# A change to a kernel

A Trainium2 kernel in raw Bass. Each change is traced through the code before it is run; then its result is given, and at the end why.

## The inputs

From the reference program:

~~~python
D_MODEL = 2048
BATCH = 1
SEQ = 256
DEPTH = 2
HEAD_DIM = 128
A_HEADS = 6
A_HALF = HEAD_DIM // 2
A_WIDTH = A_HEADS * HEAD_DIM
B_HEADS = 6
B_WIDTH = B_HEADS * HEAD_DIM
B_Q_RANK = 512
B_KV_RANK = 256
IDX_HEADS = 16
IDX_DIM = 64
TOPK_MAX = 256
C_GROUPS = 4
C_GROUP_DIM = 128
C_WIDTH = C_GROUPS * C_GROUP_DIM
CHUNK = 128
MIX_WIDTH = A_WIDTH + B_WIDTH + C_WIDTH
IN_SIZES = (A_WIDTH, A_WIDTH, A_WIDTH, B_Q_RANK, B_KV_RANK, IDX_DIM, IDX_HEADS, C_WIDTH, C_WIDTH)
IN_COLS = sum(IN_SIZES)
MEM_LEN = 256
X_HEADS = 4
X_DIM = 128
FFN_HIDDEN = ((-(-8 * D_MODEL // 3) + 255) // 256) * 256
REL_BUCKETS = 32
REL_MAX_DIST = 128
REL_HEADS = A_HEADS + B_HEADS
Q_BLOCK = 128
EPS = 1e-6
DEPTH_2 = 1
HEAD_DIM_2 = 64
N_Q_HEADS = D_MODEL // 128
N_KV_HEADS = 4
Q_PER_KV = N_Q_HEADS // N_KV_HEADS
ATTN_W = N_Q_HEADS * HEAD_DIM_2
KV_W = N_KV_HEADS * HEAD_DIM_2
WINDOW = 128
BLOCK = 128
SSM_W = D_MODEL // 2
GROUP = 16
N_GROUPS = SSM_W // GROUP
STATE = 64
NORM_EPS = 1e-6
def setup_inputs(seed=0):
    out = dict(first_inputs(seed))
    for name, value in second_inputs(seed + 1).items():
        if name != "x":
            out[name + "_2"] = value
    return out
def setup_inputs(seed=0):
    import zlib
    import numpy as np
    out = dict(_drawn_inputs(seed))
    spreads = {}
    factors = {'c_ln_g': 2.932,
     'c_ln_b': 6.368,
     'norm_w_2': 8.0,
     'q_norm_w_2': 8.0,
     'k_norm_w_2': 8.0,
     'sinks_2': 8.0,
     'A_re_2': 64.0,
     'A_im_2': 64.0,
     'log_dt_2': 64.0,
     'B_re_2': 64.0,
     'B_im_2': 64.0,
     'C_re_2': 64.0,
     'C_im_2': 64.0,
     'b_glu_2': 53.093}
    for name, (base, spread) in spreads.items():
        noise = np.random.default_rng([zlib.crc32(name.encode()), seed]).standard_normal(out[name].shape)
        drawn = base * np.exp(spread * noise) if base else spread * noise
        out[name] = __import__('jax').numpy.asarray(drawn.astype(out[name].dtype))
    for name, factor in factors.items():
        out[name] = (out[name] * factor).astype(out[name].dtype)
    return out
~~~

## The kernel

This version passes the check below. Parts that the changes do not touch are left out, as marked.

~~~python
import math
from contextlib import ExitStack
import concourse.bass as bass
import numpy as np
from concourse import mybir
F32 = mybir.dt.float32
F32R = mybir.dt.float32r
ALU = mybir.AluOpType
ACT = mybir.ActivationFunctionType
AX = mybir.AxisListType
P = 128
D = 2048
KD = D // P
T = 256
NT = T // P
L = 2
HA, HB, HX = 6, 6, 4
# ... lines 18 to 23 left out
KU = 2
W = 512
SLOTS = 4
WSLOT = KU * W
PACKED = ("va1",)
class Group:
# ... lines 30 to 36 stand in the diff
        self.blocks = width // P
def plan(specs):
    groups, unit = {}, 0
    for n, (name, kchunks, width, form) in enumerate(specs):
        groups[name] = Group(name, kchunks, width, form, unit, n)
        unit += groups[name].units
# ... lines 43 to 54 stand in the diff
LAYER += [("gate0", KD, W, "T"), ("up0", KD, W, "T")]
for _j in range(1, NJ):
    LAYER += [(f"gate{_j}", KD, W, "T"), (f"up{_j}", KD, W, "T")]
    LAYER += [(f"down{_j - 1}_{n}", 4, W, "T") for n in range(4)]
# ... lines 59 to 65 stand in the diff
    SECOND += [(f"ga{_n}", KD, W, "T"), (f"ap{_n}", 8, W, "T")]
SECOND += [("z0", KD, W, "C"), ("z1", KD, W, "C")]
SECOND += [(f"gs{_n}", KD, W, "T") for _n in range(4)]
for _n in range(2):
# ... lines 70 to 75 stand in the diff
def numbered(names):
    assert len(names) % 2 == 0, len(names)
    return {n: i for i, n in enumerate(names)}
def woven(groups, steps):
    units = [("unit", g, n) for g in groups for n in range(g.units)]
# ... lines 81 to 87 left out
MIX_ORDER = (2, 0, 1, 3)
def mixing_steps():
    ends, at = {}, 0
# ... lines 91 to 97 stand in the diff
    steps += [(at + 0.75 * n, "ix", n // 4, n % 4) for n in range(8)]
    steps += [(at + 6 + 0.75 * n, "top", 0, n, n + 1) for n in range(TOPK // 8)]
    steps += [(at + 12 + 1.2 * n, "top", 1, n, n + 1) for n in range(TOPK // 8)]
    for tag, at, pitch, late in (("b", ends["uk1"] + 2, 2.7, (1, 2, 3, 4)),
# ... lines 102 to 104 left out
        if tag == "a":
            spaced = [(p + (name in ("aT", "aV") and k == 5), n, name, k) for p, n, name, k in spaced]
            spaced = [(max(p, ends["va1"] + 1.6) if name == "aV" else p, n, name, k) for p, n, name, k in spaced]
        steps += [(p, name, k) for p, _, name, k in sorted(spaced, key=lambda e: (e[0], e[3], e[1]))]
# ... lines 109 to 117 stand in the diff
    if step in ("aL", "aT", "aV", "bL", "bT", "bV"):
        return [f"{step}{at[0]}"]
    if step in ("wL", "wT", "wV"):
# ... lines 121 to 137 left out
NCT = 8
def second_steps():
    steps = [(1, "head_rows"), (5, "head_turns")]
# ... lines 141 to 147 stand in the diff
        at += SG[name].units
        ends[name] = at
    steps = [(ends[name] + (3 if name == "ag0" else 1), "out", name) for name in names[:-1]] + \
        sorted(steps, key=lambda step: (step[0], step[-1] if len(step) == 3 else -1))
    for n, (name, at) in enumerate((("ag0", 4.5), ("ag1", 2.5))):
        steps += [(ends[name] + at, "silu", name), (ends[name] + at + 1.5, "ag_mul", n),
                  (ends[name] + at + 2.7, "ag_high", n), (ends[name] + at + 3.9, "ag_low", n)]
# ... lines 155 to 161 stand in the diff
        scan = [(0, "inputs", c, "re"), (1, "inputs", c, "im"), (11.9, "outputs", c), (12.9, "skip", c)]
        scan += [(0.6 + 0.6 * n, "back", c, n) for n in range(6)]
# ... lines 164 to 186 left out
    def __init__(self, layer, turn=None):
        self.layer, self.turn = layer, turn
    def n(self, kind, count):
        per, step, before = COUNTS[kind] if isinstance(kind, str) else (kind, 0, 0)
        if self.layer is None:
            return count
        value = self.layer * per + (before + count)
        return value if self.turn is None or not step else self.turn * step + value
# ... lines 195 to 213 left out
def build(nc, stream, x, mem, x_cols, mem_cols, params, rows, post_g, sparams, sinks, onehot, rel, b_rows, c_pack, out,
          toep_scratch, mem_scratch, turn_scratch, map_scratch, b_scratch, u_scratch):
    ctx = ExitStack()
    with ctx:
        place = [nc.sbuf_base + (-nc.sbuf_base) % 512]
        base = place[0]
        ctx.enter_context(nc.sbuf_tensor("arena", [P, (nc.sbuf_usable_end - base) // 4 - 16], F32))
        def at_offset(name, offset, shape, dt=F32):
            return nc.alloc_sbuf_tensor_at(name, shape, dt, offset=offset)
        def sb(name, shape, dt=F32):
            here = place[0]
            place[0] += (int(np.prod(shape[1:])) * 4 + 63) // 64 * 64
            assert place[0] <= nc.sbuf_usable_end - 64, (name, place[0])
            return at_offset(name, here, shape, dt)
        raw = [sb(f"raw{s}", [P, KU, W]) for s in range(SLOTS)]
        hi = [sb(f"hi{s}", [P, KU, W], F32R) for s in range(SLOTS)]
# ... lines 230 to 237 stand in the diff
        par_at = place[0]
        par = sb("par", [P, NPC])
# ... lines 240 to 250 left out
        lg = [at_offset(f"lg{n}", gpost_at + n * 4096, [P, 4, T]) for n in range(2)]
# ... lines 252 to 258 left out
        QA = sb("QA", [P, HA, T])
# ... lines 260 to 262 left out
        kaT = sb("kaT", [P, HA, T])
# ... lines 264 to 267 left out
        ckv = sb("ckv", [P, NT, 336])
# ... lines 269 to 284 left out
        rsb = sb("rsb", [P, T])
# ... lines 286 to 306 left out
        rsb2 = at_offset("rsb2", par_at, [P, T])
        rs_wide2 = at_offset("rs_wide2", par_at + 1024, [P, NT, P])
        m_at = row_at
        uT = at_offset("uT", m_at, [P, NCT, T])
# ... lines 311 to 347 left out
        acc = [ctx.enter_context(nc.psum_tensor(f"acc{n}", [P, NT, W], F32)) for n in range(2)]
        tp = [ctx.enter_context(nc.psum_tensor(f"tp{n}", [P, 4, T], F32)) for n in range(2)]
        accC = [a[:, :, :].rearrange("p a (b t) -> p (a b) t", t=T) for a in acc]
        def sem(name):
            return ctx.enter_context(nc.semaphore(name))
        raw_loaded = [sem(f"raw_loaded{s}") for s in range(SLOTS)]
# ... lines 354 to 359 stand in the diff
        tp_read = [sem(f"tp_read{n}") for n in range(2)]
# ... lines 361 to 401 left out
        cu_scaled = sem("cu_scaled")
        cu_ready = sem("cu_ready")
# ... lines 404 to 420 left out
        gated_c = sem("gated_c")
# ... lines 422 to 451 left out
        u_scaled = sem("u_scaled")
# ... lines 453 to 456 left out
        whole = sem("whole")
# ... lines 458 to 494 left out
        def flat(tensor):
# ... lines 496 to 502 stand in the diff
            return NARROW.get(u, W) if pos.layer in range(L) else W
# ... lines 504 to 510 left out
            return tp[turn % 2]
        def after_turn(eng, pos, turn):
# ... lines 513 to 519 stand in the diff
        SCALE_A, SCALE_B = 64 ** -0.5, P ** -0.5
        TWO_PI_HI = 6.28125
# ... lines 522 to 569 left out
                sp.dma_start(out[t * P:(t + 1) * P, 3 * W:4 * W], h[:, t, 3 * W:4 * W]).then_inc(out_stored, 16)
            sp.wait_ge(out_stored, 80)
# ... lines 572 to 578 stand in the diff
                        if also_read is not None:
                            also_read()
# ... lines 581 to 585 left out
                    pe.wait_ge(split_done, pos.n("unit", g.unit + n + 1 + SLOTS))
                    for k in range(g.ku):
                        c = n * g.ku + k
                        first, final = c == 0, c == g.kchunks - 1
                        high, low = part_of(hi[s], g, k), part_of(lo[s], g, k)
                        if g.form == "T":
                            for t in range(NT):
                                o = a[:, t, 0:g.width]
                                ah, al = a_h[:, c, t * P:(t + 1) * P], a_l[:, c, t * P:(t + 1) * P]
# ... lines 595 to 600 stand in the diff
                                wh, wl = hi[s][:, k, b * P:(b + 1) * P], lo[s][:, k, b * P:(b + 1) * P]
                                nc.tensor.matmul(o, wh, a_h[:, c, :], start=first and b % 2 == 0, stop=False,
                                                 skip_group_check=True)
                                nc.tensor.matmul(o, wh, a_l[:, c, :], start=False, stop=False, skip_group_check=True)
                                last = nc.tensor.matmul(o, wl, a_h[:, c, :], start=False, stop=final,
                                                        skip_group_check=True)
                    last.then_inc(unit_used, 1)
            def first_unit(pos, g, a_h, a_l):
                s = g.unit % SLOTS
                pe.wait_ge(acc_read[g.parity], pos.n("acc", g.turn + 1))
                pe.wait_ge(hi_done, g.unit + 1)
                for c in range(g.ku):
                    for b in range(g.blocks):
                        o, wh = accC[g.parity][:, b, :], hi[s][:, c, b * P:(b + 1) * P]
                        nc.tensor.matmul(o, wh, a_h[:, c, :], start=c == 0 and b % 2 == 0, stop=False,
                                         skip_group_check=True)
                        nc.tensor.matmul(o, wh, a_l[:, c, :], start=False, stop=False, skip_group_check=True)
                pe.wait_ge(split_done, g.unit + 1 + SLOTS)
# ... lines 619 to 622 left out
                last.then_inc(unit_used, 1)
            def last_product(pos, g, a_h, a_l, also_read=None):
                early = g.units - 2
# ... lines 626 to 628 left out
                for t in range(NT):
                    for n in range(early, g.units):
                        if n == 0 and t == 0:
                            pe.wait_ge(acc_read[g.parity], pos.n("acc", g.turn + 1))
# ... lines 633 to 635 left out
                        if t == 0:
                            pe.wait_ge(split_done, pos.n("unit", g.unit + n + 1 + SLOTS))
# ... lines 638 to 644 left out
                        if t == NT - 1:
                            last.then_inc(unit_used, 1)
# ... lines 647 to 654 left out
            def norm(pos, k, tag, turns):
                def part(q, ts):
# ... lines 657 to 672 left out
            def raw_norm(pos, k, tag, turns, g):
# ... lines 674 to 687 left out
                pe.wait_ge(acc_read[g.parity], pos.n("acc", g.turn + 1))
# ... lines 689 to 724 left out
            pe.sem_inc(unit_used, SLOTS)
            pe.wait_ge(const_ready, 1)
            pos = Pos(None)
            def mem_ready(n):
                pe.wait_ge(mem_half, n + 1)
                if n == 2:
                    pe.wait_ge(start_loaded, 32)
                    pe.wait_ge(acc_read[1], 1)
# ... lines 733 to 747 left out
            for n in range(MG["mem_k1"].units):
                product(pos, MG["mem_k1"], xh, xl, only=n, quad_ready=lambda q: pe.wait_ge(mem_split, q + 1))
            product(pos, MG["mem_v1"], xh, xl)
            for layer in range(L):
                pos = Pos(layer)
                ready = raw_norm(pos, 0, "pre", LTP, LG["cq"]) if layer else given_rows(pos)
                for step, *at in MIX:
# ... lines 755 to 800 left out
                    elif step == "aL":
# ... lines 802 to 808 stand in the diff
                                half = slice(64 * m, 64 * m + 64)
# ... lines 810 to 861 left out
                branch_products(pos, 0, "wo", xh, xl, lambda q: pe.wait_ge(mix_split, pos.n(4, q + 1)))
# ... lines 863 to 865 left out
                pe.wait_ge(acc_read[free.parity], pos.n("acc", free.turn + 1))
# ... lines 867 to 877 left out
                values = acc[LG["xq"].parity]
# ... lines 879 to 936 left out
            for step, *at in SMIX:
# ... lines 938 to 983 left out
                elif step == "inputs":
                    c, part = at
# ... lines 986 to 1029 left out
            def ahead(self, pos, g, limit=LU + SLOTS):
                while self.next < min(g.end + self.LEAD, limit):
                    self.split(pos, self.next)
                    self.next += 1
            def before(self, pos, g, n, limit):
                while self.next < min(g.unit + n + 1 + self.LEAD, limit):
                    self.split(pos, self.next)
                    self.next += 1
# ... lines 1038 to 1040 left out
        def _(act):
            def split(pos, u):
                s = u % SLOTS
                act.wait_ge(raw_loaded[s], pos.n("raw", 16 * (u // SLOTS + 1)))
                act.wait_ge(unit_used, pos.n("unit", u + 1))
# ... lines 1046 to 1048 left out
            def copy_group(pos, g, out, func=ACT.Copy):
# ... lines 1050 to 1052 left out
                nc.scalar.activation(out, a, func).then_inc(acc_read[g.parity], 1)
            def scaled_group(pos, g, out, func=ACT.Copy):
                units.ahead(pos, g)
                a = see_group(act, pos, g)
# ... lines 1057 to 1062 stand in the diff
                    if branch is not None:
                        hold(act, h_quads, pos.n(24, 8 * branch + 7 + t), passed)
# ... lines 1065 to 1138 left out
            for q in range(4):
                if q:
                    units.before(pos, MG["mem_k0"], (-3, -2, -1, 1)[q], MU)
                if q == 3:
                    act.wait_ge(toep_full, 1)
                    nc.scalar.activation(toep[:, :], acc[1][0:12, 0, 0:TOEP], ACT.Copy).then_inc(toep_copied, 1)
# ... lines 1145 to 1173 left out
            for q in range(4):
# ... lines 1175 to 1177 left out
                act.wait_ge(unit_used, g.unit + 2 * q + 2 + SLOTS)
# ... lines 1179 to 1181 left out
            def mem_values(l):
# ... lines 1183 to 1189 left out
                last.then_inc(acc_read[g.parity], 1)
# ... lines 1191 to 1209 left out
            for q in range(4):
                g = MG["mem_v1"]
                units.before(pos, g, 2 * q + 1, MU + SLOTS)
                act.wait_ge(unit_used, g.unit + 2 * q + 2 + SLOTS)
# ... lines 1214 to 1224 left out
            for layer in range(L):
# ... lines 1226 to 1234 left out
                for step, *at in MIX:
                    if step == "unit":
                        units.before(pos, *at, LU + SLOTS)
                    elif step == "out":
                        name = at[0]
                        out, func = {
# ... lines 1241 to 1245 left out
                            "va0": (va[:, :, 0:W], ACT.Copy), "va1": (va[:, :, W:HA * P], ACT.Copy),
                            "cv": (cv[:, :, :], ACT.Gelu_apprx_tanh),
# ... lines 1248 to 1262 stand in the diff
                            copy_group(pos, LG[name], out, func)
# ... lines 1264 to 1321 left out
                    elif step == "mix":
                        n = at[0]
                        s = MIX_ORDER.index(n)
                        if n == 3:
                            units.before(pos, LG["wo0"], 2, LU + SLOTS)
# ... lines 1327 to 1333 stand in the diff
                raw_norm(pos, 1, "xpre", LTP, lambda c: pcol("x_pre_g", c), LG["xq"])
# ... lines 1335 to 1364 left out
                def gate(pos, j):
# ... lines 1366 to 1374 left out
                    last.then_inc(acc_read[g.parity], 1)
# ... lines 1376 to 1399 left out
                else:
                    act.dma_start(craw[:, :, :, :].rearrange("p m s w -> p (m s w)"), c_pack).then_inc(craw_loaded, 16)
                    for j in range(1, NJ):
# ... lines 1403 to 1408 left out
                        if makes:
# ... lines 1410 to 1419 left out
                            last.then_inc(whole, 1)
# ... lines 1421 to 1461 left out
            def ahead(name):
                units.ahead(pos, SG[name], SU)
            def read_out(name, out, func=ACT.Copy):
# ... lines 1465 to 1467 left out
                nc.scalar.activation(out, a[:, :, :], func).then_inc(acc_read[g.parity], 1)
            def scaled_out(name, out, func=ACT.Copy):
# ... lines 1470 to 1474 left out
                last.then_inc(acc_read[g.parity], 1)
# ... lines 1476 to 1484 left out
            def mix_high(q):
                o = see_turn(act, pos, STP[f"mix{q}"])
                nc.scalar.activation(xh[:, 4 * q:4 * q + 4, :], o[:, :, :], ACT.Copy).then_inc(mix_hi, 1)
# ... lines 1488 to 1498 left out
            for step, *at in SMIX:
                if step == "unit":
# ... lines 1501 to 1514 stand in the diff
                elif step == "silu":
# ... lines 1516 to 1573 left out
                elif step == "b_spread":
# ... lines 1575 to 1579 left out
                        last = nc.scalar.activation(wide[:, :, 64 * q:64 * q + 64], b_part[:, :, :], ACT.Copy,
                                                    scale=spar[0:96, at_:at_ + 1])
# ... lines 1582 to 1588 stand in the diff
                elif step == "u_store":
# ... lines 1590 to 1598 left out
                elif step == "ys_high":
# ... lines 1600 to 1604 left out
                    nc.scalar.activation(ysh[:, half, :], uT[:, half, :], ACT.Copy).then_inc(ys_hi, 1)
            b_glu = SC["b_glu"].start
            for n in range(2):
# ... lines 1608 to 1615 left out
                last.then_inc(acc_read[g.parity], 1)
# ... lines 1617 to 1629 left out
        def _(dve):
            def split(pos, u):
                s = u % SLOTS
                dve.wait_ge(hi_done, pos.n("unit", u + 1))
# ... lines 1634 to 1656 left out
            def branch_out(pos, k, groups, add=False):
# ... lines 1658 to 1662 left out
                for n, g in enumerate(groups):
# ... lines 1664 to 1675 left out
                    part = y[:, :, n * W:(n + 1) * W]
# ... lines 1677 to 1679 left out
                    if not add and n < 3:
                        nc.vector.tensor_tensor(part[:, 1, :], a[:, 1, :], row_gain, ALU.mult).then_inc(y_taken, 1)
                        dve.wait_ge(first_squares, pos.n(6, 3 * k + n + 1))
                        nc.vector.tensor_tensor(part[:, 0, :], a[:, 0, :], row_gain, ALU.mult)\
                          .then_inc(acc_read[g.parity], 1)
                    elif not add:
# ... lines 1686 to 1691 left out
                        nc.vector.tensor_tensor(part[:, 1, :], a[:, 1, :], row_gain, ALU.mult)\
                          .then_inc(acc_read[g.parity], 1)
                    elif n < 2:
                        nc.vector.tensor_tensor(part, part, a[:, :, :], ALU.add).then_inc(acc_read[g.parity], 1)
                        dve.wait_ge(out_squares, pos.n(15, 5 * k + n + 1))
                        nc.vector.tensor_tensor(part, part, gains(n), ALU.mult)
                    elif n == 2:
                        nc.vector.tensor_tensor(part[:, 0, :], part[:, 0, :], a[:, 0, :], ALU.add).then_inc(y_third, 1)
                        nc.vector.tensor_tensor(part[:, 1, :], part[:, 1, :], a[:, 1, :], ALU.add)\
                          .then_inc(acc_read[g.parity], 1)
                    else:
                        nc.vector.tensor_tensor(part[:, 0, :], part[:, 0, :], a[:, 0, :], ALU.add).then_inc(y_half, 1)
# ... lines 1704 to 1706 left out
                        nc.vector.tensor_tensor(part[:, 1, :], part[:, 1, :], a[:, 1, :], ALU.add).then_inc(y_half, 1)
                        dve.drain().then_inc(acc_read[g.parity], 1)
# ... lines 1709 to 1744 left out
            def maxima(k, src, heads, S, scale):
                nc.vector.tensor_reduce(mx[k % 2][:, 0:heads], src, AX.X, ALU.max)
# ... lines 1747 to 1752 stand in the diff
                dve.sem_inc(tp_read[n], 1)
# ... lines 1754 to 1768 left out
            def mem_keys(l):
                g = MG[f"mem_k{l}"]
                a = see_group(dve, pos, g)
                nc.vector.tensor_tensor(memkv[:, l, 0, :].rearrange("p (b t) -> p b t", t=T), a[:, :, :],
                                        rsb[:, :].unsqueeze(1).to_broadcast([P, 4, T]), ALU.mult)\
                  .then_inc(acc_read[g.parity], 1)
            for q in range(4):
# ... lines 1776 to 1781 left out
                if q == 0:
                    dve.wait_ge(in_roots, NT)
                    nc.vector.tensor_copy(rs_wide[:, :, :], rs.unsqueeze(2).to_broadcast([P, NT, P])).then_inc(mem_spread, 1)
                if q == 2:
                    for t in range(NT):
                        o = see_turn(dve, pos, MTP[f"rsb{t}"])
                        nc.vector.tensor_copy(rsb[:, t * P:(t + 1) * P], o[:, 0, 0:P])\
                          .then_inc(tp_read[MTP[f"rsb{t}"] % 2], 1)
# ... lines 1790 to 1853 left out
            for layer in range(L):
# ... lines 1855 to 1867 left out
                for step, *at in MIX:
# ... lines 1869 to 1874 left out
                    elif step == "rsb":
                        for t in range(NT):
                            o = see_turn(dve, pos, LTP[f"rsb{t}"])
# ... lines 1878 to 1892 stand in the diff
                            nc.vector.tensor_scalar(cq[:, t, :], cq[:, t, :], lrs[:, t:t + 1], None, ALU.mult)
                            nc.vector.tensor_scalar(ckv[:, t, 0:2 * P], ckv[:, t, 0:2 * P], lrs[:, 2 + t:3 + t], None, ALU.mult)
# ... lines 1895 to 1927 left out
                    elif step == "top":
                        i, first, final = at
# ... lines 1930 to 2028 left out
                    elif step == "c":
                        o = see_turn(dve, pos, LTP["c"])
                        for t in range(NT):
# ... lines 2032 to 2046 stand in the diff
                        if n == 3:
                            units.before(pos, LG["wo0"], 2, LU + SLOTS)
# ... lines 2049 to 2095 left out
                def across(pos, j):
                    dve.wait_ge(x_hi, pos.n("hi", HIS[f"h{j}"] + 1))
                    o = tp[LTP[f"h{j}"] % 2]
                    high, low = (h2h, h2l) if j == NJ - 1 else (hTh, hTl)
                    nc.vector.tensor_tensor(low[:, :, :], o[:, :, :], high[:, :, :].bitcast(F32), ALU.subtract)\
                      .then_inc(tp_read[LTP[f"h{j}"] % 2], 1)
                def gate(pos, j):
# ... lines 2103 to 2112 left out
                    last.then_inc(acc_read[g.parity], 1)
                    dve.drain().then_inc(gated, 1)
                def down(pos, j):
                    for n in range(4):
# ... lines 2117 to 2126 left out
                        nc.vector.tensor_tensor(y[:, :, n * W:(n + 1) * W], y[:, :, n * W:(n + 1) * W], a[:, :, :],
                                                ALU.add).then_inc(acc_read[g.parity], 1)
# ... lines 2129 to 2141 left out
                else:
                    def make_maps(part):
                        gain = [ssm[:, 1 + m, :].unsqueeze(2).to_broadcast([P, 4 * NCT, 32]) for m in range(2)]
                        first, other = ctmp[0][:, :, :], ctmp[1][:, :, :]
# ... lines 2146 to 2158 left out
                    for j in range(1, NJ):
# ... lines 2160 to 2165 left out
                        elif c < NCT:
                            units.before(pos, g, 3, LU + SLOTS)
                            dve.wait_ge(whole, c + 1)
# ... lines 2169 to 2191 left out
            def ahead(name):
                units.ahead(pos, SG[name], SU)
# ... lines 2194 to 2198 left out
            nc.vector.tensor_copy(rs_wide2[:, :, :], rs.unsqueeze(2).to_broadcast([P, NT, P])).then_inc(rs_spread, 1)
# ... lines 2200 to 2208 left out
            for t in range(NT):
                o = see_turn(dve, pos, STP[f"rsb{t}"])
                nc.vector.tensor_copy(rsb2[:, t * P:(t + 1) * P], o[:, 0, 0:P]).then_inc(tp_read[STP[f"rsb{t}"] % 2], 1)
            ahead("kv")
            after_group(dve, pos, SG["kv"])
            def by_rows(name, out):
                g = SG[name]
                a = see_group(dve, pos, g)
                return nc.vector.tensor_tensor(out, a[:, :, :], rsb2[:, :].unsqueeze(1).to_broadcast([P, 4, T]),
                                               ALU.mult).then_inc(acc_read[g.parity], 1)
            def head_rows():
# ... lines 2220 to 2222 left out
                nc.vector.tensor_reduce(qss[:, 32:40], sq.rearrange("p t (n d) -> p (t n) d", d=64), AX.X, ALU.add)\
                  .then_inc(q_squares, 1)
# ... lines 2225 to 2231 stand in the diff
                    keys = kv[:, t, 0:256].rearrange("p (g d) -> p g d", d=64)
                    roots_ = qrs[:, 32 + 4 * t:36 + 4 * t].unsqueeze(2).to_broadcast([P, 4, 64])
# ... lines 2234 to 2251 left out
            for step, *at in SMIX:
# ... lines 2253 to 2261 left out
                elif step == "w_weights":
# ... lines 2263 to 2269 left out
                    e = ze[k % 2][:, :, 0:S]
                    nc.vector.tensor_tensor(e, e, rc[k % 2].unsqueeze(2).to_broadcast([P, 4, S]), ALU.mult)\
# ... lines 2272 to 2289 stand in the diff
                          .then_inc(acc_read[g.parity], 1)
# ... lines 2291 to 2295 left out
                elif step == "ag_mul":
# ... lines 2297 to 2301 left out
                    part = attnT[:, 4 * n:4 * n + 4, :]
                    nc.vector.tensor_tensor(part, part, sg2[:, :, :], ALU.mult).then_inc(ag_mul, 1)
# ... lines 2304 to 2367 left out
            for n in range(2):
# ... lines 2369 to 2377 left out
                last.then_inc(acc_read[g.parity], 1)
# ... lines 2379 to 2391 left out
            for n in range(4):
# ... lines 2393 to 2402 left out
                part = y[:, :, n * W:(n + 1) * W]
# ... lines 2404 to 2407 left out
            for n in range(3):
# ... lines 2409 to 2411 left out
                part = h[:, :, n * W:(n + 1) * W]
# ... lines 2413 to 2416 left out
            part, a = h[:, :, 3 * W:4 * W], acc[g.parity]
# ... lines 2418 to 2421 left out
        def _(pool):
# ... lines 2423 to 2528 left out
            pool.dma_start(sink[:, :], sinks.to_broadcast([P, NQ])).then_inc(sink_loaded, 16)
# ... lines 2530 to 2546 left out
def units_of(w, group):
    w = np.asarray(w)
    k, width = w.shape
# ... lines 2550 to 2552 left out
    return out.reshape(group.units, P, KU * W)
def columns(v):
# ... lines 2555 to 2560 stand in the diff
    for n in range(3):
        blocks[f"qk{n}"] = w_in[:, n * W:(n + 1) * W]
    for name, lo_, hi_ in (("va0", 1536, 2048), ("va1", 2048, 2304), ("cq", 2304, 2816), ("ckv", 2816, 3152),
                           ("cu", 3152, 3664), ("cv", 3664, 4176)):
        blocks[name] = w_in[:, lo_:hi_]
    for tag, w in (("uq", a["b_w_uq"]), ("uk", a["b_w_uk"]), ("uv", a["b_w_uv"])):
        w = w[l].reshape(w.shape[1], -1)
# ... lines 2568 to 2573 stand in the diff
        rows = a["w_out"][l].reshape(4, D // 4, D)[list(MIX_ORDER)].reshape(D, D)
        blocks[f"wo{n}"] = rows[:, n * W:(n + 1) * W]
# ... lines 2576 to 2596 left out
def second_blocks(a):
    w_in, at, blocks = a["w_in_2"], 0, {}
    for names, width in ((["q0", "q1"], 1024), (["kv"], W), (["ag0", "ag1"], 1024), (["u0", "u1"], 1024),
                         (["z0", "z1"], 1024), ([f"ga{n}" for n in range(4)], D), ([f"gs{n}" for n in range(4)], D)):
# ... lines 2601 to 2606 stand in the diff
        blocks[f"out{n}"] = a["w_out_2"][:, cols]
        blocks[f"glu{'a' if n < 2 else 'b'}{n % 2}"] = a["w_glu_2"][:, cols]
    return blocks
def second_params(a):
    state = lambda v: np.asarray(v).reshape(32, P).T
    cols = {"norm_w": columns(a["norm_w_2"]), "mem_g": columns(a["mem_g"]), "q_w": np.tile(a["q_norm_w_2"], 2)[:, None],
# ... lines 2613 to 2615 left out
            "halves": np.tile(np.repeat(np.eye(2, dtype=np.float32), 16, axis=0), (4, 1))}
# ... lines 2617 to 2627 left out
def kernel(**inputs):
# ... lines 2629 to 2632 left out
    for l in range(L):
        blocks = layer_blocks(a, l)
# ... lines 2635 to 2666 left out
~~~

## The check

Each version is built for the chip and then run in the instruction-level simulator with its race detector on. The run must end, and the outputs must be finite and agree with the reference within bounds. A version can fail by a data race, a semaphore race, a deadlock, NaN or inf, wrong values, a read of memory that it has not written, or a refusal by the build. The simulator fills memory that was never written with NaN and refuses most reads of bytes that still belong to an earlier tile. The race detector takes semaphore waits and drains, with what follows from them, as order. Queue order serves between TensorE's matmuls and transposes, except in the row-tile case below; on another engine it does not order a compute instruction's write after an earlier compute instruction's read, whatever the distance. It also counts as data races, when nothing orders them, two engines on one PSUM bank and 32-partition quadrant, reads included; two matmuls from different row tiles of one tiling mode into one bank and quadrant; and two Pool instructions in which different Q7 cores both read or both write the same 16 partitions, the cores being counted from each operand's start partition. A wait on an engine's compute instruction covers its earlier compute instructions. Most reads of SBUF or PSUM bytes last written under another tensor's name are refused, padding included.

## Change 1, to the kernel above

~~~diff
--- before.py
+++ after.py
@@ -30,7 +30,8 @@
     def __init__(self, name, kchunks, width, form, unit, index):
         self.name, self.kchunks, self.width, self.form = name, kchunks, width, form
         self.unit, self.index = unit, index
-        self.ku = KU * W // width if name in PACKED else KU
+        self.packed = name in PACKED or form == "F"
+        self.ku = KU * W // width if self.packed else KU
         self.units = kchunks // self.ku
         self.parity, self.turn = index % 2, index // 2
         self.end = unit + self.units
@@ -43,12 +44,22 @@
     assert unit % SLOTS == 0 and len(specs) % 2 == 0
     return groups, unit
 NJ = FF // W
+def halves(specs, names):
+    for name, kchunks, width, form in specs:
+        if name in names:
+            yield from ((name + part, kchunks, width // 2, "F") for part in "ab")
+        else:
+            yield name, kchunks, width, form
+FOLDED = ("qk0", "qk1", "qk2", "cu", "u0", "u1")
+FOLDS = {name + part: 2 * n + (part == "b") for names in (FOLDED[:4], FOLDED[4:]) for n, name in enumerate(names)
+         for part in "ab"}
 START = [(f"mem_{a}{l}", KD, W, form) for l in range(L) for a, form in (("k", "C"), ("v", "T"))]
 MG, MU = plan(START)
 LAYER = [("cq", KD, W, "T"), ("ckv", KD, 336, "T"), ("qk0", KD, W, "C"), ("qi0", 4, W, "C"), ("uv1", 2, 256, "T"),
          ("qi1", 4, W, "C"), ("uv0", 2, W, "T"), ("qk1", KD, W, "C"), ("uq0", 4, W, "C"), ("uk0", 2, W, "C"),
          ("uq1", 4, 256, "C"), ("uk1", 2, 256, "C"), ("qk2", KD, W, "C"), ("va0", KD, W, "T"), ("va1", KD, 256, "T"),
          ("cv", KD, W, "T"), ("cu", KD, W, "C")]
+LAYER = list(halves(LAYER, FOLDED))
 MIXING = [name for name, *_ in LAYER]
 LAYER += [(f"wo{n}", KD, W, "T") for n in range(4)]
 LAYER += [("xq", KD, W, "C")] + [(f"xo{n}", 4, W, "T") for n in range(4)]
@@ -59,7 +70,7 @@
 LAYER += [(f"down{NJ - 1}_{n}", 4, W, "T") for n in range(4)]
 LG, LU = plan(LAYER)
 LN = len(LAYER)
-NARROW = {g.unit + n: g.width for g in LG.values() if g.name not in PACKED and g.width < W for n in range(g.units)}
+NARROW = {g.unit + n: g.width for g in LG.values() if not g.packed and g.width < W for n in range(g.units)}
 SECOND = [("q0", KD, W, "T"), ("q1", KD, W, "T"), ("kv", KD, W, "T"), ("u0", KD, W, "C"), ("u1", KD, W, "C")]
 SECOND += [("ag0", KD, W, "C"), ("ag1", KD, W, "C")]
 for _n in range(4):
@@ -70,6 +81,7 @@
     SECOND += [(f"glub{_n}", 8, W, "C"), (f"glua{_n}", 8, W, "C")]
 SECOND += [(f"sp{_n}", 8, W, "T") for _n in range(4)]
 SECOND += [(f"out{n}", KD, W, "T") for n in range(4)]
+SECOND = list(halves(SECOND, FOLDED))
 SECOND += [("end", 0, W, "T")] if len(SECOND) % 2 else []
 SG, SU = plan(SECOND)
 PAIRS = [(i, hp) for i in range(NT) for hp in range(3)]
@@ -91,7 +103,8 @@
     for name in MIXING:
         at += LG[name].units
         ends[name] = at
-    steps = [(ends[name] + (name not in ("ckv", "cu")), "out", name) for name in MIXING]
+    early = ("ckv", "cub", "qk1a", "qk1b")
+    steps = [(ends[name] + (name not in early), "out", name) for name in MIXING]
     steps += [(ends["cq"] + 2, "rs"), (ends["cq"] + 4, "rsb")]
     steps += [(ends["ckv"], "latents"), (ends["ckv"] + 3, "bq"), (ends["ckv"] + 3, "bkv")]
     at = ends["qi1"] + 2
@@ -109,9 +122,9 @@
     steps += [(ends["cv"] + 1.8, "v_stats"), (ends["cv"] + 2.9, "v_rows"), (ends["cv"] + 6, "c")]
     for t, at in enumerate((ends["va1"] + 7.7, ends["va1"] + 12.3)):
         steps += [(at, "oa_squares", t), (at + 1.6, "oa_scale", t)]
-    at = ends["cu"]
-    steps += [(at - 4, "mix", MIX_ORDER[0]), (at, "oa_across"), (at, "mix", MIX_ORDER[1]), (at, "mix", MIX_ORDER[2])]
-    steps = [step for step in steps if step[1:] != ("out", "cu")] + [(at, "out", "cu"), (at, "mix", MIX_ORDER[3])]
+    at = ends["cub"]
+    steps += [(at - 2, "mix", MIX_ORDER[0]), (at, "oa_across"), (at, "mix", MIX_ORDER[1]), (at, "mix", MIX_ORDER[2])]
+    steps = [step for step in steps if step[1:] != ("out", "cub")] + [(at, "out", "cub"), (at, "mix", MIX_ORDER[3])]
     return woven([LG[name] for name in MIXING], steps)
 MIX = mixing_steps()
 def turns_of(step, *at):
@@ -141,7 +154,8 @@
     for k in range(8):
         at = 6 + 2 * k
         steps += [(at, "wL", k), (at + 1, "wE", k), (at + 2, "w_weights", k), (at + 3, "wT", k), (at + 4, "wV", k)]
-    names = ["u0", "u1", "ag0", "ag1"] + [f"{a}{n}" for n in range(4) for a in ("ga", "ap")] + ["z0", "z1"]
+    names = ["u0a", "u0b", "u1a", "u1b", "ag0", "ag1"]
+    names += [f"{a}{n}" for n in range(4) for a in ("ga", "ap")] + ["z0", "z1"]
     names += ["gs0", "gs1", "gs2", "gs3"]
     at, ends = 0, {}
     for name in names:
@@ -155,7 +169,7 @@
     steps += [(ends[name] + 2.5, "silu", name) for name in ("z0", "z1")]
     steps += [(0, "turns", 0), (24, "stack", 0), (24.6, "turns", 1), (26, "b_spread", 0)]
     for n in range(2):
-        at = ends[f"u{n}"]
+        at = ends[f"u{n}b"]
         steps += [(at + 1.6, "u_high", n), (at + 2.6, "u_low", n), (at + (4, 6)[n], "u_store", n)]
     pitch = 12.2
     for c in range(NCT):
@@ -230,8 +244,8 @@
         lo = [sb(f"lo{s}", [P, KU, W], F32R) for s in range(SLOTS)]
         h = sb("h", [P, NT, D])
         x_at = place[0]
-        xh = sb("xh", [P, KD, T], F32R)
-        xl = sb("xl", [P, KD, T], F32R)
+        xhl = sb("xhl", [P, 2, KD, T], F32R)
+        xh, xl = xhl[:, 0, :, :], xhl[:, 1, :, :]
         y_at = place[0]
         y = sb("y", [P, NT, D])
         mixT = at_offset("mixT", y_at, [P, KD, T])
@@ -354,6 +368,7 @@
         hi_done = sem("hi_done")
         split_done = sem("split_done")
         out_first = sem("out_first")
+        fold_half = sem("fold_half")
         unit_used = sem("unit_used")
         acc_read = [sem(f"acc_read{n}") for n in range(2)]
         tp_full = sem("tp_full")
@@ -496,7 +511,7 @@
             names = " ".join("abcd"[:len(tensor.shape) - 1])
             return tensor[tuple(slice(None) for _ in tensor.shape)].rearrange(f"p {names} -> p ({names})")
         def part_of(slot, g, k):
-            if g.name in PACKED:
+            if g.packed:
                 return flat(slot)[:, k * g.width:(k + 1) * g.width]
             return slot[:, k, 0:g.width]
         def width_of(pos, u):
@@ -513,7 +528,10 @@
             eng.wait_ge(tp_read[turn % 2], pos.n("turn2", turn // 2 + 2))
         def see_group(eng, pos, g):
             eng.wait_ge(unit_used, pos.n("unit", g.end + SLOTS))
-            return (accC if g.form == "C" else acc)[g.parity]
+            return (acc if g.form == "T" else accC)[g.parity]
+        def qk_part(name):
+            first = 4 * int(name[2]) + 2 * "ab".index(name[3])
+            return (QA if first < HA else kaT)[:, first % HA:first % HA + 2, :]
         def after_group(eng, pos, g):
             eng.wait_ge(acc_read[g.parity], pos.n("acc", g.turn + 2))
         passed = sem("passed")
@@ -572,7 +590,7 @@
         @block.tensor
         def _(pe):
             def product(pos, g, a_h, a_l, only=None, quad_ready=None, unit_ready=None, also_read=None):
-                a = (accC if g.form == "C" else acc)[g.parity]
+                a = (acc if g.form == "T" else accC)[g.parity]
                 for n in range(g.units) if only is None else (only,):
                     if n == 0:
                         pe.wait_ge(acc_read[g.parity], pos.n("acc", g.turn + 1))
@@ -595,6 +613,13 @@
                                 nc.tensor.matmul(o, ah, high, start=first, stop=False)
                                 nc.tensor.matmul(o, ah, low, start=False, stop=False)
                                 last = nc.tensor.matmul(o, al, high, start=False, stop=final)
+                        elif g.form == "F":
+                            for b in range(g.blocks):
+                                wh, wl = high[:, b * P:(b + 1) * P], low[:, b * P:(b + 1) * P]
+                                nc.tensor.matmul(a[:, 2 * b:2 * b + 2, :], wh, xhl[:, :, c, :], start=first, stop=False,
+                                                 skip_group_check=True)
+                                last = nc.tensor.matmul(a[:, 2 * b, :], wl, a_h[:, c, :], start=False, stop=final,
+                                                        skip_group_check=True)
                         else:
                             for b in range(g.blocks):
                                 o = a[:, b, :]
@@ -802,7 +827,8 @@
                         k = at[0]
                         i, hp = PAIRS[k]
                         if k == 0:
-                            after_group(pe, pos, LG["qk2"])
+                            for name in ("qk2a", "qk2b"):
+                                after_group(pe, pos, LG[name])
                         o = take_turn(pe, pos, LTP[f"aL{k}"])
                         for hh in range(2):
                             for m in range(2):
@@ -1057,6 +1083,10 @@
                 for t in range(NT):
                     last = nc.scalar.activation(out[:, t, :], a[:, t, 0:g.width], func, scale=rs[:, t:t + 1])
                 last.then_inc(acc_read[g.parity], 1)
+            def fold_out(pos, g, out):
+                units.ahead(pos, g, SU if pos.layer == L else LU + SLOTS)
+                a = see_group(act, pos, g).rearrange("p (b m) t -> p b m t", m=2)
+                nc.scalar.activation(out, a[:, :, 1, :], ACT.Copy).then_inc(fold_half, 1)
             def squares_in(pos, src, branch=None):
                 for t in range(NT):
                     act.drain()
@@ -1248,15 +1278,19 @@
                         }.get(name, (None, None))
                         if name == "cq":
                             act.wait_ge(in_roots, pos.n("norm", NT))
-                        if name == "cu":
-                            units.ahead(pos, LG[name])
-                            act.drain()
-                            units.before(pos, LG["wo0"], 1, LU + SLOTS)
-                            act.wait_ge(cu_scaled, pos.n(1, 1))
-                            nc.scalar.activation(lg[0][:, :, :], lg[0][:, :, :], ACT.Gelu_apprx_tanh)\
-                              .then_inc(cu_ready, 1)
-                        elif name in ("qk0", "qk1", "qk2"):
-                            units.ahead(pos, LG[name])
+                        if name in ("cua", "cub"):
+                            halves_ = [lg[0][:, 2 * n:2 * n + 2, :] for n in range(2)]
+                            if name == "cua":
+                                fold_out(pos, LG[name], halves_[0])
+                            else:
+                                act.wait_ge(cu_scaled, pos.n(2, 1))
+                                nc.scalar.activation(halves_[0], halves_[0], ACT.Gelu_apprx_tanh).then_inc(cu_ready, 1)
+                                fold_out(pos, LG[name], halves_[1])
+                                units.before(pos, LG["wo0"], 1, LU + SLOTS)
+                                act.wait_ge(cu_scaled, pos.n(2, 2))
+                                nc.scalar.activation(halves_[1], halves_[1], ACT.Gelu_apprx_tanh).then_inc(cu_ready, 1)
+                        elif name[:2] == "qk":
+                            fold_out(pos, LG[name], qk_part(name))
                         elif name in ("cq", "ckv", "va0", "va1", "cv"):
                             scaled_group(pos, LG[name], out, func)
                         else:
@@ -1327,7 +1361,7 @@
                         act.drain()
                         if n == 3:
                             act.wait_ge(gated_c, pos.n(1, 1))
-                        act.wait_ge(unit_used, pos.n("unit", LG["cu"].unit + 2 * s + 2 + SLOTS))
+                        act.wait_ge(unit_used, pos.n("unit", LG["cub"].unit + s + 1 + SLOTS))
                         nc.scalar.activation(xh[:, 4 * s:4 * s + 4, :], mixT[:, 4 * n:4 * n + 4, :], ACT.Copy)\
                           .then_inc(mix_hi, 1)
                 squares_out(pos, 0, [LG[f"wo{n}"] for n in range(4)])
@@ -1501,14 +1535,18 @@
                     units.before(pos, *at, SU)
                 elif step == "out":
                     name = at[0]
-                    n = int(name[-1])
-                    if name in ("ga0", "ga1", "ga2", "ga3"):
+                    if name[0] == "u":
+                        n = 2 * int(name[1]) + "ab".index(name[2])
+                        fold_out(pos, SG[name], uT[:, 2 * n:2 * n + 2, :])
+                    elif name in ("ga0", "ga1", "ga2", "ga3"):
+                        n = int(name[-1])
                         if n:
                             after_group(act, pos, SG[f"ap{n - 1}"])
                         else:
                             act.wait_ge(ag_mul, 2)
                         gate_out(name, sgr[:, :, :])
                     elif name in ("gs0", "gs1", "gs2", "gs3"):
+                        n = int(name[-1])
                         if n == 0:
                             after_group(act, pos, SG["ap3"])
                         gate_out(name, gsv[:, :, n * W:(n + 1) * W])
@@ -1582,7 +1620,7 @@
                     last.then_inc(b_spread, 1)
                 elif step == "u_high":
                     n = at[0]
-                    act.wait_ge(u_scaled, n + 1)
+                    act.wait_ge(u_scaled, 2 * n + 2)
                     if n:
                         act.wait_ge(u_stored, 32)
                     nc.scalar.activation(u_half[0][:, :, :], uT[:, 4 * n:4 * n + 4, :], ACT.Copy).then_inc(u_hi, 1)
@@ -1747,6 +1785,16 @@
                 dve.drain()
                 nc.vector.tensor_scalar(nmx[k % 2][:, 0:heads], mx[k % 2][:, 0:heads], -scale, None, ALU.mult)\
                   .then_inc(max_ready, 1)
+            def folded(pos, g, out, rows):
+                a = see_group(dve, pos, g).rearrange("p (b m) t -> p b m t", m=2)
+                dve.wait_ge(fold_half, pos.n(8, FOLDS[g.name] + 1))
+                nc.vector.tensor_tensor(out, out, a[:, :, 0, :], ALU.add).then_inc(acc_read[g.parity], 1)
+                dve.drain()
+                return nc.vector.tensor_tensor(out, out, rows[:, :].unsqueeze(1).to_broadcast([P, 2, T]), ALU.mult)
+            def gate_c(pos, n):
+                dve.wait_ge(cu_ready, pos.n(2, n + 1))
+                part = mixT[:, 12 + 2 * n:14 + 2 * n, :]
+                return nc.vector.tensor_tensor(part, part, lg[0][:, 2 * n:2 * n + 2, :], ALU.mult)
             dve.sem_inc(split_done, SLOTS)
             for n in range(2):
                 dve.sem_inc(acc_read[n], 1)
@@ -1878,15 +1926,8 @@
                             nc.vector.tensor_copy(rsb[:, t * P:(t + 1) * P], o[:, 0, 0:P])\
                               .then_inc(tp_read[LTP[f"rsb{t}"] % 2], 1)
                         dve.drain()
-                    elif step == "out" and at[0] in ("qk0", "qk1", "qk2"):
-                        g = LG[at[0]]
-                        a = see_group(dve, pos, g)
-                        for out_, first, final in {"qk0": [(QA[:, 0:4, :], 0, 4)],
-                                                   "qk1": [(QA[:, 4:6, :], 0, 2), (kaT[:, 0:2, :], 2, 4)],
-                                                   "qk2": [(kaT[:, 2:6, :], 0, 4)]}[at[0]]:
-                            last = nc.vector.tensor_tensor(out_, a[:, first:final, :], rsb[:, :].unsqueeze(1)
-                                                           .to_broadcast([P, final - first, T]), ALU.mult)
-                        last.then_inc(acc_read[g.parity], 1)
+                    elif step == "out" and at[0][:2] == "qk":
+                        folded(pos, LG[at[0]], qk_part(at[0]), rsb)
                     elif step == "latents":
                         dve.wait_ge(lat_roots, pos.n(1, 1))
                         for t in range(NT):
@@ -2032,15 +2073,15 @@
                             last = nc.vector.tensor_tensor(mixT[:, 12:16, t * P:(t + 1) * P], o[:, :, t * P:(t + 1) * P],
                                                            row[:, BR["b_s"]].rearrange("p (g t) -> p g t", t=P), ALU.add)
                         last.then_inc(tp_read[LTP["c"] % 2], 1)
-                    elif step == "out" and at[0] == "cu":
-                        a = see_group(dve, pos, LG["cu"])
-                        nc.vector.tensor_tensor(lg[0][:, :, :], a[:, :, :], rsb[:, :].unsqueeze(1).to_broadcast([P, 4, T]),
-                                                ALU.mult).then_inc(acc_read[LG["cu"].parity], 1)
+                    elif step == "out" and at[0][:2] == "cu":
+                        n = "ab".index(at[0][2])
+                        if n:
+                            gate_c(pos, 0)
+                        folded(pos, LG[at[0]], lg[0][:, 2 * n:2 * n + 2, :], rsb)
                         dve.drain().then_inc(cu_scaled, 1)
-                        units.before(pos, LG["wo0"], 1, LU + SLOTS)
-                        dve.wait_ge(cu_ready, pos.n(1, 1))
-                        nc.vector.tensor_tensor(mixT[:, 12:16, :], mixT[:, 12:16, :], lg[0][:, :, :], ALU.mult)\
-                          .then_inc(gated_c, 1)
+                        if n:
+                            units.before(pos, LG["wo0"], 1, LU + SLOTS)
+                            gate_c(pos, 1).then_inc(gated_c, 1)
                     elif step == "mix":
                         n = at[0]
                         s = MIX_ORDER.index(n)
@@ -2225,7 +2266,7 @@
                 dve.wait_ge(q_roots, 1)
                 rows_ = flat(qt).rearrange("p (n d) -> p n d", d=64)
                 nc.vector.tensor_tensor(rows_, rows_, qrs[:, 0:32].unsqueeze(2).to_broadcast([P, 32, 64]), ALU.mult)
-                units.before(pos, SG["u0"], 3, SU)
+                units.before(pos, SG["u0a"], 3, SU)
                 dve.drain()
                 dve.wait_ge(q_roots, 2)
                 for t in range(NT):
@@ -2272,18 +2313,19 @@
                       .then_inc(weights_ready, 1)
                 elif step == "out":
                     name = at[0]
-                    n = int(name[-1])
-                    if name in ("u0", "u1"):
-                        by_rows(name, uT[:, 4 * n:4 * n + 4, :])
+                    if name[0] == "u":
+                        n = 2 * int(name[1]) + "ab".index(name[2])
+                        folded(pos, SG[name], uT[:, 2 * n:2 * n + 2, :], rsb2)
                         dve.drain().then_inc(u_scaled, 1)
                     elif name in ("ag0", "ag1"):
                         by_rows(name, sg2[:, :, :])
                         dve.drain().then_inc(ag_scaled, 1)
                     elif name in ("z0", "z1"):
+                        n = int(name[-1])
                         by_rows(name, zs[:, 4 * n:4 * n + 4, :])
                         dve.drain().then_inc(z_scaled, 1)
                     elif name in ("ap0", "ap1", "ap2", "ap3"):
-                        g = SG[name]
+                        g, n = SG[name], int(name[-1])
                         after_group(dve, pos, SG[f"ga{n}"])
                         a = see_group(dve, pos, g)
                         nc.vector.tensor_tensor(y[:, :, n * W:(n + 1) * W], sgr[:, :, :], a[:, :, :], ALU.mult)\
@@ -2555,6 +2597,11 @@
     return np.asarray(v).reshape(-1, P).T
 def across(rows):
     return np.asarray(rows).T.reshape(KD, P, T).transpose(1, 0, 2).reshape(P, KD * T)
+def halved(blocks):
+    for name in FOLDED:
+        if name in blocks:
+            whole = blocks.pop(name)
+            blocks[name + "a"], blocks[name + "b"] = whole[:, :W // 2], whole[:, W // 2:]
 def layer_blocks(a, l):
     w_in = a["w_in"][l]
     blocks = {}
@@ -2568,6 +2615,7 @@
         blocks[f"{tag}0"], blocks[f"{tag}1"] = w[:, :W], w[:, W:]
     w = a["b_w_qidx"][l].reshape(W, -1)
     blocks["qi0"], blocks["qi1"] = w[:, :W], w[:, W:]
+    halved(blocks)
     blocks["xq"] = a["x_wq"][l].reshape(D, W)
     xo = a["x_wo"][l].reshape(W, D)
     for n in range(4):
@@ -2601,6 +2649,7 @@
         for n, name in enumerate(names):
             blocks[name] = w_in[:, at + n * W:at + (n + 1) * W]
         at += width
+    halved(blocks)
     for n in range(4):
         cols = slice(n * W, (n + 1) * W)
         blocks[f"ap{n}"], blocks[f"sp{n}"] = a["w_attn_proj_2"][:, cols], a["w_ssm_proj_2"][:, cols]
~~~

### Trace

1. Hunks in order.
- `Group`: form "F" is packed; `ku` = 1024/256 = 4, so 4 units and 2 blocks.
- `halves`, `FOLDS`, `LAYER`, `NARROW`, `SECOND`: qk0-2, cu, u0, u1 each split into a and b.
- `mixing_steps`, `second_steps`: new names, `early` outs, first mix at `at - 2`.
- `xhl` [P,2,16,256] replaces `xh` and `xl`; new semaphore `fold_half`.
- `part_of`, `see_group`, `qk_part`, `product`: "F" uses `accC`, two matmuls per block.
- `aL`: waits on qk2a and qk2b.
- ScalarE: `fold_out` into `QA`, `kaT`, `lg[0]`, `uT`; gelu in halves; mix wait; `u_scaled` count.
- VectorE: `folded`, `gate_c`, new qk, cu and u outs.
- Host: `halved`.

2. Plan. Two halves of 4 units replace 8 units, so `LU` and `SU` are unchanged. `LAYER` gains 4 groups and `SECOND` gains 2, so both length parities hold. `part_of` reads columns k·256 up to 1024, the full slot. The packing lines of `units_of` are left out; the printed reshape uses `group.units`. `halved(blocks)` runs after `qk` and `cu` are filled, so the names exist.

3. `xhl`. It takes 32 KiB at `x_at`, the same bytes in the same order as the two old tensors. All writes to `xh` and `xl` now carry the name `xhl`, which is the name the new matmul reads. The step between halves is 4096 elements, inside one partition row and below the 32768 at which the Trainium skill, SBUF — State Buffer, says the step field overflows.

4. PSUM. Does `start=first` wipe a live sum? `a[:, 2*b:2*b+2, :]` is 512 fp32: bank 0 of the accumulator for b=0, bank 1 for b=1. The Trainium skill, PSUM — Partial Sum Buffer, says a starting matmul clears the written-bits of its own bank only. At c=0 the wide matmul starts bank b and writes all 512 columns, and the `wl` matmul adds into the first 256. For c=1 to 15 both add. Slice 2b holds wh·xh + wl·xh and slice 2b+1 holds wh·xl. The view "p (b m) t" gives m=1 to ScalarE and m=0 to VectorE, so their sum is the old three terms.

5. Two engines on one bank? ScalarE's copy increments `fold_half`, and `folded` waits on it before its add touches the bank. The add increments `acc_read[g.parity]` once per group, and TensorE reuses the bank only after that. ScalarE increments in the order qk0a=1 … qk2b=6, cua=7, cub=8, matching `FOLDS`+1. Layer 1 waits 9 to 16. The second part waits 17 to 20 with `pos.layer == L`, the value `fold_out` tests; the line building that `pos` is left out.

6. Indices. `qk_part` gives 0, 2, 4 to `QA[0:2]`, `[2:4]`, `[4:6]` and 6, 8, 10 to `kaT[0:2]`, `[2:4]`, `[4:6]`, as in the old map. `rsb` is made at 8+4 = 12 and ends in a drain; qk0a is read out at 20+1 = 21. `uT` slices are 0:2 to 6:8. Each `out` is written by ScalarE before the add reads it.

7. The removed qk block put `acc_read` on the final write; now the multiply follows the increment. Can `aL` read unscaled rows? A wait on a VectorE instruction covers its earlier ones, so the qk2b add covers every multiply except its own on `kaT[:, 4:6]`. `PAIRS` first reaches hp=2 at k=2. That multiply stands at E+1, with E the end of qk2b. Every later VectorE increment that TensorE waits for covers it, among them `split_done` for the va0 units split afterwards. Two earlier pairs stand before k=2, but the exact position of `aL2`, its head index and `LEAD` are left out. No race follows from the printed lines.

8. Mix wait. s=0 waits `cub.unit + 1 + SLOTS`: cub unit 0, chunks 0-3, is done before `xh[:, 0:4]` is overwritten. s=2 waits unit 2, chunks 8-11. s=3 waits `cub.end + SLOTS`. cua's reads of `xhl` are earlier in TensorE's queue and are covered. At `at - 2` both engines have already split cub units 0 and 1, so the wait can be met. VectorE's writes of `xl` are left out.

9. cu chain, layer 0. cua at `at - 3`: copy (`fold_half` 7), add, drain, multiply, drain (`cu_scaled` 1). cub at `at`: ScalarE waits `cu_scaled` 1, gelu (`cu_ready` 1), copy (`fold_half` 8). VectorE runs `gate_c(0)`, `folded`, then `cu_scaled` 2. ScalarE's second gelu gives `cu_ready` 2, and `gate_c(1)` gives `gated_c` 1, which also covers `gate_c(0)`. Layer 1 uses 3 and 4. The copy is issued before `units.before(wo0, 1)`, and wo0 shares its accumulator with cua, released earlier. No wait points forward, so no cycle forms.

10. The removed `act.drain()`. Each gelu waits on `cu_scaled`, which follows `fold_half`, which covers ScalarE's earlier work. The write of `lg[0][:, 0:2]` moves from `at` to `at - 3` = end of va1 + 13. The last `oa_squares` is at +12.3, which places the attention pairs before it. The other users of `lg` are left out.

11. `gate_c(0)` now precedes the drain that used to part it from step "c". With `at` = end of cv + 8, "c" writes `mixT[:, 12:16]` at `at - 2`, and `gate_c(0)` reads and rewrites `mixT[:, 12:14]` at `at`. Step "c" does not read `mixT`, so this is not a write after a read. The Trainium skill, VectorE: DVE Perf Modes, warns that a read directly after a write on this engine can be stale, and says one intervening operation removes that. Two unit steps and the mix steps s=0, 1, 2 lie between; their VectorE bodies, with any waits or drains, are left out. The printed lines show no semaphore for this pair, only distance.

12. Second part. `u_scaled` rises by a drain per half. `u_high` 0 waits 2 and `u_high` 1 waits 4, each 0.6 after its b out. `SG["u0a"]` starts at the old u0 unit, so `before(…, 3)` splits the same units. The first write of `uT` moves from 9 to 5, on ScalarE, behind `unit_used`; earlier tenants of `row_at` are left out. `n` is redefined in each printed branch that uses it.

13. Weighing. No fault that is certain on every schedule was found: sums, indices and semaphore counts agree. The possible faults, in order, are a data race at `gate_c(0)` against "c", at `aL2` against the qk2b multiply, and at the earlier writes of `lg[0]` and `uT`; each would need unseen lines to be adverse. The riskiest new access that the printed code decides is the shared read of the accumulator banks, closed by `dve.wait_ge(fold_half, pos.n(8, FOLDS[g.name] + 1))`. The version is expected to pass.

Verdict before the run: it passes the check (chance of passing: 68 in 100).

### Result

The version passed the check. It also gave the right result on a Trainium2 chip.

## Why change 1 passed

A near version read memory that it had not written, or went out of bounds:

~~~text
RuntimeError: Attempt to read data for sbuf tensor xhl_64 (id: 22) accessed memory that's potentially conflicting with
  - xh_62 (line 236, 
~~~

From that version to this one:

~~~diff
--- before.py
+++ after.py
@@ -245,7 +245,6 @@
         h = sb("h", [P, NT, D])
         x_at = place[0]
-        xh = sb("xh", [P, KD, T], F32R)
-        xl = sb("xl", [P, KD, T], F32R)
-        xhl = at_offset("xhl", x_at, [P, 2, KD, T], F32R)
+        xhl = sb("xhl", [P, 2, KD, T], F32R)
+        xh, xl = xhl[:, 0, :, :], xhl[:, 1, :, :]
         y_at = place[0]
         y = sb("y", [P, NT, D])
~~~

The change needs one matmul to stream both halves of the activations at once: `xhl[:, :, c, :]` covers chunk c of the high half and of the low half, 16·256 = 4096 elements apart. The bytes it reads are written through `xh` and `xl`. The check refuses most reads of bytes last written under another tensor's name, and the message applies that rule.

The near version kept `xh = sb("xh", …)` and `xl = sb("xl", …)` as tensors of their own and laid `xhl = at_offset("xhl", x_at, …)` over the same 32768 bytes per partition. The writes through `xh` and `xl` carried those names, and none carried the name `xhl`. The run stopped at a read of `xhl_64` conflicting with `xh_62`. The message does not name the instruction; it is likely the wide "F" matmul of `qk0a`, the only printed reader of `xhl` and the first "F" group.

This version allocates `xhl = sb("xhl", [P, 2, KD, T], F32R)` and takes `xh, xl = xhl[:, 0, :, :], xhl[:, 1, :, :]` as views, so writer and reader share one tensor. Addresses and byte order are the same in both versions, so the near version would likely compute the same values on a chip (no chip run of it is shown).

The other risk, two engines on one accumulator bank, is closed by `dve.wait_ge(fold_half, pos.n(8, FOLDS[g.name] + 1))`.

The trace in hindsight. Step 3 decided it: writes to `xh` and `xl` carry the name `xhl`, which the new matmul reads; the near version failed exactly there. Steps 4 and 5 closed the PSUM start flags and the shared banks.

Steps 2, 5, 7, 8, 10, 11 and 12 rested partly on left-out lines. Step 11 left `gate_c(0)` against step "c" open; the one intervening operation it cited is a chip measurement, not an order that the check lists. The pass with the race detector on, and the right result on the chip, settle the doubts of steps 7, 10, 11 and 12 for this version, without showing which lines give the order.

To carry over. When a change adds a wider operand over bytes that existing tensors fill, check that the writers use views of that same tensor: an alias placed with `at_offset` is read under a name that never wrote the bytes, and the simulator refuses most such reads.
